# A change to a kernel

A Trainium2 kernel in Tile for eight cores. Each change is traced through the code before it is run; then its result is given, and at the end why.

## The inputs

From the reference program:

~~~python
D_MODEL = 1024
BATCH = 1
SEQ = 128
DEPTH = 2
DEC_BATCH = 1
DEC_SEQ = 1024
PAST_LEN = 256
GRID_W = 64
N_MIXERS = 2
N_HYENA = (DEPTH + 1) // 2
N_MLA = DEPTH // 2
EPS = 1e-6
HY_WIDTH = D_MODEL
SHORT_CONV = 3
FILTER_BANDS = 16
FILTER_EMB = 1 + 2 * FILTER_BANDS
FILTER_HIDDEN = 64
FAST_DECAY_PCT = 0.3
SLOW_DECAY_PCT = 1.5
DECAY_TARGET = 1e-2
N_HEADS = 16
Q_LORA = 384
KV_LORA = 256
QK_NOPE = 64
QK_ROPE = 32
V_HEAD = 64
ROPE_THETA = 10000.0
Q_BLOCK = 128
MLA_IN = Q_LORA + KV_LORA + QK_ROPE + N_HEADS * V_HEAD
kernel_name = 'hybrid_hyena_mla_diffusion_step'
_drawn_inputs = setup_float32
def setup_float32(seed: int = 0) -> dict:
    key = jax.random.key(0)
    ks = iter(jax.random.split(key, 40))
    f32 = jnp.float32
    def nrm(shape, s=1.0):
        return jax.random.normal(next(ks), shape, f32) * s
    D = D_MODEL
    return {
        'x_prompt': nrm((BATCH, SEQ, D)),
        'x_sample': nrm((DEC_BATCH, DEC_SEQ, D)),
        'cache_ckv': nrm((DEC_BATCH, N_MLA, PAST_LEN, KV_LORA)),
        'cache_kpe': nrm((DEC_BATCH, N_MLA, PAST_LEN, QK_ROPE)),
        'c': nrm((DEC_BATCH, D)),
        'c_ctx': nrm((D,)),
        'norm_w': 1.0 + nrm((DEPTH, D), 0.02),
        'ada_w': nrm((DEPTH, D, 3 * D), 0.5 * D ** -0.5),
        'ada_b': nrm((DEPTH, 3 * D), 0.02),
        'hy_w_in': nrm((N_HYENA, D, 4 * HY_WIDTH), D ** -0.5),
        'hy_conv_w': nrm((N_HYENA, SHORT_CONV, 3 * HY_WIDTH), 0.5),
        'hy_conv_b': nrm((N_HYENA, 3 * HY_WIDTH), 0.02),
        'hy_f_w1': nrm((N_HYENA, FILTER_EMB, FILTER_HIDDEN), FILTER_EMB ** -0.5),
        'hy_f_b1': nrm((N_HYENA, FILTER_HIDDEN), 0.02),
        'hy_f_freq': 1.0 + nrm((N_HYENA, FILTER_HIDDEN), 0.1),
        'hy_f_w2': nrm((N_HYENA, FILTER_HIDDEN, FILTER_HIDDEN), FILTER_HIDDEN ** -0.5),
        'hy_f_b2': nrm((N_HYENA, FILTER_HIDDEN), 0.02),
        'hy_f_w3': nrm((N_HYENA, FILTER_HIDDEN, 2 * HY_WIDTH), FILTER_HIDDEN ** -0.5),
        'hy_f_bias': nrm((N_HYENA, HY_WIDTH), 0.1),
        'hy_w_out': nrm((N_HYENA, HY_WIDTH, D), HY_WIDTH ** -0.5),
        'mla_w_in': nrm((N_MLA, D, MLA_IN), D ** -0.5),
        'mla_q_norm': 1.0 + nrm((N_MLA, Q_LORA), 0.02),
        'mla_w_qb': nrm((N_MLA, Q_LORA, N_HEADS * (QK_NOPE + QK_ROPE)), Q_LORA ** -0.5),
        'mla_kv_norm': 1.0 + nrm((N_MLA, KV_LORA), 0.02),
        'mla_w_kvb': nrm((N_MLA, KV_LORA, N_HEADS * (QK_NOPE + V_HEAD)), KV_LORA ** -0.5),
        'mla_w_o': nrm((N_MLA, N_HEADS * V_HEAD, D), (N_HEADS * V_HEAD) ** -0.5),
        'final_norm': 1.0 + nrm((D,), 0.02),
    }
def setup_float32(seed=0):
    import zlib
    import numpy as np
    out = dict(_drawn_inputs(seed))
    spreads = {}
    factors = {'cache_ckv': 8.0,
     'cache_kpe': 8.0,
     'norm_w': 2.977,
     'hy_conv_b': 8.0,
     'hy_f_b1': 8.0,
     'hy_f_freq': 8.0,
     'hy_f_b2': 8.0,
     'hy_f_bias': 3.347,
     'mla_q_norm': 8.0,
     'mla_kv_norm': 7.321,
     'final_norm': 7.588}
    for name, (base, spread) in spreads.items():
        noise = np.random.default_rng([zlib.crc32(name.encode()), seed]).standard_normal(out[name].shape)
        drawn = base * np.exp(spread * noise) if base else spread * noise
        out[name] = __import__('jax').numpy.asarray(drawn.astype(out[name].dtype))
    for name, factor in factors.items():
        out[name] = (out[name] * factor).astype(out[name].dtype)
    return out
def setup_inputs():
    return {k: jnp.asarray(v).astype(jnp.bfloat16) for k, v in setup_float32(0).items()}
~~~

## The kernel

This version passes the check below. Parts that the changes do not touch are left out, as marked.

~~~python
import math
import ml_dtypes
import numpy as np
import concourse.bass as bass
from concourse import mybir
from concourse.kernels.custom_comms.operand import get_peer_info
from concourse.libnrt import PhysicalAddress, logical_to_physical_core_id
from concourse.kernels.custom_comms.mesh import tile_mesh_allgather_device, tile_mesh_alltoall_device
AF = mybir.ActivationFunctionType
ALU = mybir.AluOpType
AX = mybir.AxisListType
BF = mybir.dt.bfloat16
H = mybir.dt.float16
# ... lines 14 to 26 left out
def _consts():
# ... lines 28 to 46 left out
    P = np.stack(
        [
            np.cos(angp(k)) / 16.0,
            np.sin(angp(ks)) / 16.0,
            (np.cos(angp(k)) * wp).T,
            (np.sin(angp(ks)) * wp).T,
# ... lines 53 to 62 left out
    P = np.concatenate([P, ex[None]])
# ... lines 64 to 66 left out
    def feats(L):
        f32 = np.float32
        tt = np.linspace(0.0, 1.0, L, dtype=f32)[:, None]
        w = (f32(2.0 * math.pi / L) * np.arange(L, dtype=f32))[:, None]
        bands = np.linspace(1e-4, 15, 16, dtype=f32)[None, :]
        z = np.concatenate([tt, np.cos(bands * w), -np.sin(bands * w)], axis=-1).astype(np.float32)
        return z.T
    z = np.concatenate([feats(1024), feats(128)], axis=1)
    z0 = z.astype(bf16)
    z1 = (z - z0.astype(np.float32)).astype(bf16)
    z2 = (z - z0.astype(np.float32) - z1.astype(np.float32)).astype(bf16)
    c["ZF"] = np.concatenate([z0, z1, z2], axis=0)
    mx = math.log(1e-2) / 0.3
    mn = math.log(1e-2) / 1.5
    d = np.abs(np.linspace(mn, mx, 1024, dtype=np.float32)).reshape(8, 128)
    tt = np.concatenate([np.linspace(0.0, 1.0, 1024, dtype=np.float32), np.linspace(0.0, 1.0, 128, dtype=np.float32)])
    c["DC"] = np.exp(-tt[None, None, :] * d[:, :, None]).astype(np.float16)
    inv = (10000.0 ** (-np.arange(0, 16, 2, dtype=np.float32) / 16.0)).astype(np.float32)
    tok = np.arange(1024)
    ar = (tok // 64)[:, None] * inv
    ac = (tok % 64)[:, None] * inv
# ... lines 88 to 94 stand in the diff
    for r in range(8):
        own[r, :, :, 16:80] = cs[:, :, r * 64 : r * 64 + 64].transpose(1, 0, 2)
        own[r, :, :, 80:144] = cs[:, :, 512 + r * 64 : 576 + r * 64].transpose(1, 0, 2)
    c["CO"] = own
    return c
def kernel(tc, ins, outs):
    nc = tc.nc
    V, S, T, P = nc.vector, nc.scalar, nc.tensor, nc.gpsimd
    C = {k: nc.inline_tensor(v, name="cst" + k) for k, v in _consts().items()}
    pid = nc.partition_id()
    c128 = bass.ds(pid * 128, 128)
    c16 = bass.ds(pid * 16, 16)
    c64a = bass.ds(pid * 64, 64)
    c64b = bass.ds(pid * 64 + 512, 64)
    with tc.sbuf_pool(name="main", bufs=1) as sb:
        def tl(shape, dt, name):
            return sb.tile(shape, dt, name=name)
        s1cm = tc.sbuf_pool(name="ph1", bufs=1)
# ... lines 113 to 118 left out
        IH = tl([128, 128], H, "IH")
# ... lines 120 to 139 left out
        def late_loads():
# ... lines 141 to 143 left out
            for t_ in range(2):
                nc.sync.dma_start(
                    out=coT[64 + 32 * t_ : 96 + 32 * t_], in_=C["CO"][bass.ds(pid, 1), :, t_, :].rearrange("a p t -> (a p) t")
# ... lines 147 to 151 left out
        def tab(nm):
            t_ = s1.tile([128, 4, 4, 512], H, name=nm, tag="tab", bufs=2)
            nc.sync.dma_start(out=t_[:], in_=C[nm][:])
            return t_
# ... lines 156 to 174 left out
        ident = IH[:]
# ... lines 176 to 186 left out
        x1T = tl([128, 8, 144], H, "x1T")
        mods = tl([128, 2, 2, 24], F32, "mods")
        A = tl([128, 2, 2, 8], F32, "A")
# ... lines 190 to 192 left out
        big = tl([128, 4, 8, 144], H, "big")
        with tc.psum_pool(name="ps1", bufs=8) as ps:
            def pb(shape, dt, name):
                return ps.tile(shape, dt, name=name, tag="b")
# ... lines 197 to 199 left out
            sc = tl([128, 8, 2], H, "sc")
            S.activation(
                sc[:].rearrange("p k c -> p c k"), vecs[:, 0:16].rearrange("p (c k) -> p c k", c=2), AF.Silu
            )
            def ada_mine(l):
                pa = pb([128, 3, 2], F32, "pa")
                for b in range(3):
                    for k in range(8):
                        T.matmul(
                            pa[:, b, :], lhsT=adaw[l][:, k, b * 128 : (b + 1) * 128], rhs=sc[:, k, :],
# ... lines 210 to 213 left out
                V.tensor_tensor(out=am[:], in0=pa[:], in1=ab.unsqueeze(2).to_broadcast([128, 3, 2]), op=ALU.add)
# ... lines 215 to 220 left out
            def ada_mods(l):
                agv = ag[l][:].rearrange("p r (b c) -> p r b c", b=3)
                for cnd in range(2):
# ... lines 224 to 226 left out
                    V.scalar_tensor_tensor(
                        out=A[:, l, cnd, :], in0=mods[:, l, cnd, 8:16], scalar=1.0,
                        in1=vecs[:, rows["nw"] + 8 * l : rows["nw"] + 8 * l + 8], op0=ALU.add, op1=ALU.mult,
# ... lines 230 to 244 left out
            def sq(a):
                jk = s1.tile([128, 1024], BF, name="jk", bufs=1)
                S.activation(jk[:], xr(a), AF.Square, scale=1.0 / 32, accum_out=ss[:, a : a + 1])
                P.tensor_tensor(out=ss[:, a : a + 1], in0=ss[:, a : a + 1], in1=epsc[:], op=ALU.add)
                P.tensor_tensor(out=rr[:, a : a + 1], in0=ss[:, a : a + 1], in1=mhalf[:], op=ALU.pow)
            def nt(a):
                xh[a] = s1.tile([128, 1024], H, name="xh", bufs=2)
                V.tensor_scalar(xh[a][:], xr(a), rr[:, a : a + 1], None, op0=ALU.mult)
                pxs[a] = pb([128, 8, 128], H, "px")
                for k in range(8):
                    T.transpose(pxs[a][:, k, :], xh[a][:, k * 128 : (k + 1) * 128], ident)
# ... lines 256 to 267 left out
            def La(i, b):
                o, w = zc[i]
                S.activation(hd[:, o : o + w], pf[i][:, 0:w], AF.Identity, scale=fv[:, 3:4], bias=fv[:, b : b + 1])
            def Lv(i):
                o, w = zc[i]
                V.tensor_scalar(nn[:, o : o + w], hd[:, o : o + w], M, -M, op0=ALU.add, op1=ALU.add)
                V.tensor_tensor(out=hd[:, o : o + w], in0=hd[:, o : o + w], in1=nn[:, o : o + w], op=ALU.subtract)
            def L1s(i):
                o, w = zc[i]
                S.activation(nn[:, o : o + w], hd[:, o : o + w], AF.Sin, scale=6.283185)
                S.activation(hq[:, 0, o : o + w], hd[:, o : o + w], AF.Sin, scale=6.283185)
# ... lines 279 to 281 left out
            def L2s(i):
                o, w = zc[i]
                S.activation(h2[:, o : o + w], hd[:, o : o + w], AF.Sin, scale=6.283185)
# ... lines 285 to 288 left out
            def hhv(h, i):
                o, w = zc[i]
                oo = o if o < 1024 else 1028
                V.tensor_tensor(out=hh[:, h, oo : oo + w], in0=pf["h", h, i][:, 0:w], in1=dec[:, o : o + w], op=ALU.mult)
            def habs(h):
                jk = s1.tile([128, 1024], BF, name="jk", bufs=1)
                S.activation(jk[:], hh[:, h, 0:1024], AF.Abs, accum_out=nrm[:, h : h + 1])
                jk = s1.tile([128, 1024], BF, name="jk", bufs=1)
                S.activation(jk[:, 0:128], hh[:, h, 1028:1156], AF.Abs, accum_out=nrm[:, 2 + h : 3 + h])
            def hfold(h):
                for j, op in enumerate((ALU.add, ALU.subtract)):
# ... lines 300 to 338 left out
            def mkwins(sl):
                for k in range(8):
                    V.tensor_scalar(wins[:, k, sl, :], win[:, k, sl, :], A[:, 0, 0, k : k + 1], None, op0=ALU.mult)
            bias = tl([128, 4], F32, "bias")
            def mkbias(bs):
                pbi = pb([128, 2], F32, "pbi")
                for i, b in enumerate(bs):
# ... lines 346 to 349 left out
                for i, b in enumerate(bs):
                    V.tensor_copy(out=bias[:, b : b + 1], in_=pbi[:, i : i + 1])
# ... lines 352 to 356 left out
            for c0, c1 in ((0, 1), (1025, 1027), (1155, 1156)):
                P.memset(u[:, :, c0:c1], 0.0)
# ... lines 359 to 366 left out
            def pev(b, i):
                o, w = zc[i]
                kw = dict(bias=bias[:, b : b + 1]) if o < 1024 else {}
                if b == 3:
                    oo = o if o < 1024 else 1026
                    S.activation(sgt[:, oo : oo + w], pf[b, i][:, 0:w], AF.Silu, **kw)
                else:
                    d = u[:, b, (1 + o if o < 1024 else 1027) :][:, 0:w]
                    S.activation(d, pf[b, i][:, 0:w], AF.Identity, **kw)
            def conv(b, out, m):
                S.activation(out, u[:, b, 1:1155], AF.Identity, scale=vec("cw1", b), bias=vec("cb", b))
                for j in (0, 2):
                    V.scalar_tensor_tensor(
                        out=out, in0=u[:, b, j : j + 1154], scalar=vec("cw%d" % j, b), in1=out, op0=ALU.mult, op1=ALU.add
                    )
                if m is not None:
                    V.tensor_tensor(out=m, in0=m, in1=out, op=ALU.mult)
# ... lines 384 to 388 left out
            V.tensor_scalar(fv[:, 3:4], fv[:, 1:2], 1.0 / (2 * math.pi), None, op0=ALU.mult)
            V.tensor_tensor(out=fv[:, 4:5], in0=fv[:, 0:1], in1=fv[:, 3:4], op=ALU.mult)
            V.tensor_tensor(out=fv[:, 5:6], in0=fv[:, 2:3], in1=fv[:, 3:4], op=ALU.mult)
            La(0, 4), La(1, 4), La(2, 4), ev(8), Lv(0), Lv(1), pev(1, 0), L1s(0), Lv(2), L1s(1), L1s(2)
            for k in range(8):
                P.tensor_scalar(
                    hT[:, k, 1024:1152], hT[:, k, 1024:1152], A[:, 0, 1, k : k + 1], mods[:, 0, 1, k : k + 1],
                    op0=ALU.mult, op1=ALU.add,
# ... lines 397 to 408 left out
            for k in range(8):
                P.tensor_scalar(wins[:, k, 0, :], win[:, k, 0, :], A[:, 0, 0, k : k + 1], None, op0=ALU.mult)
# ... lines 411 to 417 left out
            V.tensor_scalar(nrm[:, 0:4], nrm[:, 0:4], 16.0, None, op0=ALU.mult)
            V.tensor_scalar(nrm[:, 4:6], nrm[:, 1:4:2], -1.0, None, op0=ALU.mult)
            dg = s1.tile([128, 6, 128], H, name="dg")
            for i in range(6):
                V.tensor_scalar(dg[:, i, :], ident, nrm[:, i : i + 1], None, op0=ALU.mult)
            conv(1, cvv, z)
            for a in range(2):
                V.tensor_tensor(
                    out=uv[:, a, :], in0=z[:, 0:512], in1=z[:, 1023:511:-1], op=(ALU.add, ALU.subtract)[a]
# ... lines 427 to 432 left out
            for i in range(4):
# ... lines 434 to 442 left out
                S.copy(out=ffT[:, i], in_=p[:])
# ... lines 444 to 455 left out
            S.copy(out=e512[:], in_=pe[:])
# ... lines 457 to 459 left out
            def spectrum(gs):
                for g, src, par, ri, edge in gs:
                    p = pb([128, 4, 128], F32, "pf")
                    for i in range(4):
                        for kt in range(4):
                            T.matmul(
                                p[:, i, :], lhsT=TH[:, g, kt, i * 128 : (i + 1) * 128], rhs=ffT[:, src, kt, :],
                                start=(kt == 0), stop=(kt == 3 and edge is None),
                            )
                        if edge is not None:
                            T.matmul(p[:, i, :], lhsT=sgn, rhs=e512[:, edge, :], start=False, stop=True)
                    S.copy(out=HH[:, par, ri], in_=p[:])
# ... lines 472 to 480 left out
            for i in range(2):
                p = pb([128, 4, 128], H, "pf")
                for j in range(4):
                    T.transpose(p[:, j, :], uv[:, i, j * 128 : (j + 1) * 128], ident)
# ... lines 485 to 487 left out
            T.transpose(p[:], z[:, 1026:1154], ident)
# ... lines 489 to 493 left out
            S.copy(out=Hp[:, 0:2, :], in_=p[:])
# ... lines 495 to 502 left out
            S.copy(out=Zp[:], in_=pz[:])
            Yp = s1.tile([128, 4, 128], H, name="Yp")
            P.tensor_tensor(out=Yp[:, 2, :], in0=Zp[:, 0, :], in1=Hp[:, 0, :], op=ALU.mult)
            P.tensor_tensor(out=Yp[:, 3, :], in0=Zp[:, 1, :], in1=Hp[:, 1, :], op=ALU.mult)
            P.tensor_tensor(out=Yp[:, 0, :], in0=Yp[:, 2, :], in1=Yp[:, 3, :], op=ALU.subtract)
            P.tensor_tensor(out=Yp[:, 2, :], in0=Zp[:, 0, :], in1=Hp[:, 1, :], op=ALU.mult)
            P.tensor_tensor(out=Yp[:, 3, :], in0=Zp[:, 1, :], in1=Hp[:, 2, :], op=ALU.mult)
            P.tensor_tensor(out=Yp[:, 1, :], in0=Yp[:, 2, :], in1=Yp[:, 3, :], op=ALU.add)
# ... lines 511 to 513 left out
            m1 = s1.tile([128, 2, 512], H, name="m1", tag="xh", bufs=2)
            m2 = s1.tile([128, 2, 512], H, name="m2", tag="xh", bufs=2)
            def forward(g, src, par, ri):
                p = pb([128, 4, 128], F32, "pf")
                for i in range(4):
                    for kt in range(4):
                        T.matmul(
                            p[:, i, :], lhsT=TF[:, g, kt, i * 128 : (i + 1) * 128], rhs=uvT[:, src, kt, :],
                            start=(kt == 0), stop=(kt == 3),
                        )
                S.copy(out=ZZ[:, par, ri, :], in_=p[:].rearrange("p i c -> p (i c)"))
            def product(par):
                for ci, m_ in ((0, m1), (1, m2)):
                    h_ = HH[:, par] if (ci == 0 or par == 1) else HB[:]
                    V.tensor_tensor(
                        out=m_[:], in0=h_.rearrange("p r i c -> p r (i c)"),
                        in1=ZZ[:, par, ci, :].unsqueeze(1).to_broadcast([128, 2, 512]), op=ALU.mult,
# ... lines 531 to 533 left out
                V.tensor_tensor(out=yv[:, 1, :], in0=m1[:, 1, :], in1=m2[:, 0, :], op=ALU.add)
# ... lines 535 to 539 left out
            for src, n_, o in ((xoA, 80, 0), (xoB, 64, 80)):
                px = pb([128, 8, 80], BF, "px")
                for k in range(8):
                    T.transpose(px[:, k, 0:n_], src[:, k * 128 : (k + 1) * 128], identb[0:n_, 0:n_])
                pxs[o] = px
            V.tensor_tensor(
                out=snd[:, :, 0:16], in0=pyp[:].rearrange("p (r t) -> p r t", r=8),
                in1=sgt[:, 1026:1154].rearrange("p (r t) -> p r t", r=8), op=ALU.mult,
# ... lines 548 to 550 left out
            for j in range(2):
                for dst, (ri, g) in ((pQ, ((1, 1), (0, 2))[j]), (pP, ((0, 0), (1, 3))[j])):
                    for mt in range(4):
                        T.matmul(
                            dst[:], lhsT=YY[:, j, ri, mt, :], rhs=TI[:, g, mt, :],
# ... lines 556 to 558 left out
            last_act = S.copy(out=Qs[:], in_=pQ[:])
            yy = s1.tile([128, 2, 512], H, name="yy", tag="uvT")
            for h in range(2):
                yo = yy[:, 0, :] if h == 0 else yy[:, 1, ::-1]
                V.tensor_tensor(out=yo, in0=pP[:], in1=Qs[:], op=(ALU.add, ALU.subtract)[h])
                V.tensor_tensor(
                    out=snd[:, :, 16 + 64 * h : 80 + 64 * h], in0=yy[:, h, :].rearrange("p (r t) -> p r t", r=8),
                    in1=sgt[:, 512 * h : 512 * h + 512].rearrange("p (r t) -> p r t", r=8), op=ALU.mult,
                )
            tile_mesh_alltoall_device(tc, rcv[:], snd[:], replica_groups=G8)
            for src, n_, o in ((xoA, 80, 0), (xoB, 64, 80)):
                V.tensor_copy(out=xoT[:, :, o : o + n_], in_=pxs[o][:, :, 0:n_])
            ada_mods(1)
            for i, (l, c0) in enumerate(((0, 16), (1, None), (1, 0), (1, 16))):
                for cnd, o, w in ((1, 0, 16), (0, 16, 128)):
                    src = A[:, 1, cnd, :] if c0 is None else mods[:, l, cnd, c0 : c0 + 8]
                    (S.copy if i in (2, 3) else V.tensor_copy)(
                        out=big[:, i, :, o : o + w], in_=src.unsqueeze(2).to_broadcast([128, 8, w])
                    )
        s1cm.__exit__(None, None, None)
        latecm = tc.sbuf_pool(name="late", bufs=1)
        late = latecm.__enter__()
        def tl2(shape, dt, name):
            return late.tile(shape, dt, name=name)
# ... lines 583 to 586 left out
        for t_ in (csT[0:1, 0, 0:1], wmg[0:1, 0, 0:1]):
            V.tensor_copy(out=t_, in_=rcv[0:1, 0, 0:1])
# ... lines 589 to 592 left out
        sg2 = tl2([128, 8, 144], H, "sg2")
        groups = ((0, 80), (80, 64))
        gb = tl2([80, 1024], H, "gb")
        gall = tl2([128, 1024], H, "gall")
        x1t = tl2([80, 1024], H, "x1t")
        K = tl2([128, 2, 1408], H, "K")
        Q = tl2([128, 2, 1152], H, "Q")
# ... lines 600 to 607 left out
        P.tensor_copy(out=wrk[:, :, 0:32], in_=wmi[:, :, 640:672])
        for g in range(2):
            P.tensor_scalar(wr4[:, :, g, 0, :], kv4[:, :, g, 1, :], -1.0, None, op0=ALU.mult)
            P.tensor_copy(out=wr4[:, :, g, 1, :], in_=kv4[:, :, g, 0, :])
        f2 = lambda t_: t_[:].rearrange("p s t -> p (s t)")
        f3 = lambda t_: t_[:].rearrange("p r s t -> p r (s t)")
        cccm = tc.collective(replica_groups=G8, shared_outs=[f3(kvg), f3(qg)], sems=2)
        cc = cccm.__enter__()
        P.memset(VV[:, :, 1:3, :], 1.0)
        P.memset(K[32:64, 1, :], 0.0)
        P.memset(Q[32:64, 1, :], 0.0)
# ... lines 619 to 624 left out
        P.tensor_copy(out=wqn[:].rearrange("p k (h c) -> p k h c", h=2), in_=wq4[:, :, :, 0:64])
        for h in range(2):
            c0 = 64 - 64 * h
            P.tensor_copy(out=wqr[:, 0, :, c0 : c0 + 32], in_=wq4[:, :, h, 64:96])
            for g in range(2):
                P.tensor_scalar(
                    wqr[:, 1, :, c0 + 16 * g : c0 + 16 * g + 8], wq4[:, :, h, 72 + 16 * g : 80 + 16 * g], -1.0, None,
                    op0=ALU.mult,
                )
                P.tensor_copy(
                    out=wqr[:, 1, :, c0 + 16 * g + 8 : c0 + 16 * g + 16], in_=wq4[:, :, h, 64 + 16 * g : 72 + 16 * g]
                )
        S.preload_act_table_set("natural_log_exp_and_others")
        s2cm = tc.sbuf_pool(name="ph2", bufs=1)
        s2 = s2cm.__enter__()
        pscm = tc.psum_pool(name="ps2", bufs=1)
        ps = pscm.__enter__()
        ps3 = []
        BUFS = {"s": 3, "x": 3, "v": 2}
        def pb(shape, dt, name, tag="s"):
            if ps3:
                return ps3[0].tile(shape, dt, name=name, tag="v" if tag == "v" else "g", bufs=2 if tag == "v" else 1)
            return ps.tile(shape, dt, name=name, tag=tag, bufs=BUFS[tag])
# ... lines 648 to 651 left out
        V.tensor_copy(out=cT[:], in_=p[:])
# ... lines 653 to 655 left out
        V.tensor_copy(out=K[64:96, 0, 1024:1280], in_=p[64:96, :])
        V.tensor_copy(out=K[0:32, 1, 1024:1280], in_=p[64:96, :])
        xa = s2.tile([128, 8, 144], H, name="xa")
        sq = s2.tile([128, 8, 144], BF, name="sq")
        pss = pb([128, 144], F32, "pss", "v")
        def ssum(mp):
            for k in (2 * mp, 2 * mp + 1):
                T.matmul(pss[:], lhsT=ones, rhs=sq[:, k, :], start=(k == 0), stop=(k == 7))
        for mp in range(4):
            p = pb([128, 2, 144], F32, "po", "x")
            ms = slice(2 * mp, 2 * mp + 2)
            for i in range(2):
                for k in range(8):
                    T.matmul(
                        p[:, i, :], lhsT=wout[:, k, (2 * mp + i) * 128 : (2 * mp + i + 1) * 128], rhs=rcv[:, k, :],
                        start=(k == 0), stop=(k == 7),
                    )
            if mp:
                ssum(mp - 1)
            xg = s2.tile([128, 2, 144], H, name="xg", bufs=2)
            V.tensor_tensor(out=xg[:], in0=p[:], in1=big[:, 0, ms, :], op=ALU.mult)
            V.tensor_tensor(out=x1T[:, ms, :], in0=xg[:], in1=xoT[:, ms, :], op=ALU.add)
# ... lines 678 to 683 stand in the diff
        r1 = s2.tile([128, 144], F32, name="r1")
# ... lines 685 to 690 stand in the diff
            V.tensor_tensor(
                out=h2h[hf][:], in0=xa[:, ms, :], in1=r1b[:].unsqueeze(1).to_broadcast([128, 4, 144]), op=ALU.mult
            )
            V.tensor_tensor(out=h2h[hf][:], in0=h2h[hf][:], in1=big[:, 2, ms, :], op=ALU.add)
        gg = s2.tile([128, 8, 144], F32, name="gg")
        tg = s2.tile([128, 8, 144], F32, name="tg")
        def gate(mp):
            p = pb([128, 2, 144], F32, "po", "x")
            for i in range(2):
                m = 2 * mp + i
                mm(p[:, i, :], lambda k: wmg[:, k, m * 128 : (m + 1) * 128])
# ... lines 702 to 710 stand in the diff
        mineq = s2.tile([128, 3, 144], H, name="mineq")
        def mm(p, w):
            for k in range(8):
                T.matmul(p, lhsT=w(k), rhs=h2h[k // 4][:, k % 4, :], start=(k == 0), stop=(k == 7))
        if True:
            lat, rl = {}, {}
            def lat_mm(key, c0, nt, tag):
                lat[key] = pb([128, nt, 144], F32, "po", tag)
                for i in range(nt):
                    mm(lat[key][:, i, :], lambda k: wmi[:, k, c0 + i * 128 : c0 + (i + 1) * 128])
                sq_ = s2.tile([128, nt, 144], BF, name="sq" + key)
                S.activation(sq_[:], lat[key][:], AF.Square)
                return sq_
            def lat_norm(key, sq_, nt, out):
                pr = pb([128, 144], F32, "po", "v")
                for i in range(nt):
                    T.matmul(pr[:], lhsT=ones, rhs=sq_[:, i, :], start=(i == 0), stop=(i == nt - 1))
                r = s2.tile([128, 144], F32, name="r" + key)
                rstd(r[:], pr[:], 128 * nt)
                for i in range(nt):
                    V.scalar_tensor_tensor(
                        out=out[:, i, :], in0=lat[key][:, i, :], scalar=vec(key, i), in1=r[:], op0=ALU.mult, op1=ALU.mult
                    )
            sqq = lat_mm("qn", 0, 3, "s")
            sqk = lat_mm("kn", 384, 2, "x")
            lat_norm("qn", sqq, 3, mineq)
            n1 = cc.remote_dma_broadcast_einops(f3(qg), f2(mineq), remote_sem=cc.sems[1], repeat="R p f -> S p R f")
            p = pb([128, 144], F32, "po", "x")
            mm(p[64:128, :], lambda k: wrk[:, k, :])
            lat_norm("kn", sqk, 2, minek)
            k1 = s2.tile([128, 144], F32, name="k1")
            V.tensor_tensor(out=k1[64:128], in0=p[64:128], in1=coT[64:128], op=ALU.mult)
            V.tensor_copy(out=minek[64:96, 2, :], in_=k1[96:128])
            V.tensor_tensor(out=minek[64:96, 2, :], in0=k1[64:96], in1=minek[64:96, 2, :], op=ALU.add)
            n0 = cc.remote_dma_broadcast_einops(f3(kvg), f2(minek), remote_sem=cc.sems[0], repeat="R p f -> S p R f")
            gate(0), gate(1), gate(2)
            cc.wait_inc(cc.sems[1], n1, acquire=[f3(qg)])
            cc.wait_inc(cc.sems[0], n0, acquire=[f3(kvg)])
        cccm.__exit__(None, None, None)
        ya1 = tl2([64, 8, 1024], BF, "ya1")
        for t_ in (wo[0:1, 0, 0:1], fnb[0:1, 0:1]):
# ... lines 752 to 767 stand in the diff
                P.tensor_tensor(out=wog[:, k, :], in0=wo[:, k, :], in1=gall[:], op=ALU.mult)
        o2 = [tl2([128, 8, w], H, "o2%d" % i) for i, (o, w) in enumerate(groups)]
        s3 = late
        stg = s3.tile([128, 3, 128], H, name="stg")
        def ksl(slot, o, w):
            if o < 1024:
                return kvg[:, o // 128 : (o + w) // 128, slot, 16:144]
            if o < 1280:
                return cT[:, slot, o - 1024 : o - 1024 + w]
            return stg[:, slot, o - 1280 : o - 1280 + w]
        def kexp(parts, tag):
            p = pb([128, 512], F32, "pt", tag)
            o0 = parts[0][0]
            w0 = sum(w for _, w in parts)
            for o, w in parts:
                for k in range(2):
                    T.matmul(
                        p[:, o - o0 : o - o0 + w], lhsT=wkn[:, k, :], rhs=ksl(k, o, w), start=(k == 0), stop=(k == 1)
                    )
            return p, o0, w0
        def kput(pk, h, eng):
            p, o0, w0 = pk
            r = slice(64 * h, 64 * h + 64)
            if eng is S:
                S.copy(out=K[r, h, o0 : o0 + w0], in_=p[r, 0:w0])
            else:
                V.tensor_copy(out=K[r, h, o0 : o0 + w0], in_=p[r, 0:w0])
        def krope(h):
            p0 = 64 - 64 * h
            E_ = P if h else V
            E_.tensor_copy(
# ... lines 799 to 804 stand in the diff
            c0, cw = qsl[o]
# ... lines 806 to 813 stand in the diff
                p = pb([96, 512], F32, "pt", "s")
                for k in range(3):
                    T.matmul(
                        p[:, 0:w], lhsT=wqr[:, j, k, :], rhs=qg[:, :, k, c0 : c0 + cw], start=(k == 0), stop=(k == 2)
                    )
                if o < 1024:
                    V.tensor_tensor(out=qt1[:, j, :], in0=p[:], in1=csT[:, j, o : o + w], op=ALU.mult)
            for h in range(2):
                p0 = 64 - 64 * h
                if o < 1024:
                    (P if o else V).tensor_tensor(
                        out=Q[p0 : p0 + 32, h, o : o + w], in0=qt1[p0 : p0 + 32, 0, :], in1=qt1[p0 : p0 + 32, 1, :],
# ... lines 826 to 832 stand in the diff
            p = pb([128, 4, 2, 64], F32, "pt", "s")
            for i, kt in enumerate(kts):
                for k in range(2):
                    T.matmul(
# ... lines 837 to 844 stand in the diff
        tiles.insert(8, None)
# ... lines 846 to 901 stand in the diff
                dst = o2[0][:, q0 // 64 : (q0 + qw) // 64, 16:80]
            else:
                dst = o2[1][:, (q0 - 512) // 64 : (q0 - 512 + qw) // 64, :]
            nr = qw // dst.shape[2]
            V.tensor_tensor(
                out=dst[n0 : n0 + 64], in0=po[n0 : n0 + 64, c0 : c0 + qw].rearrange("p (r t) -> p r t", r=nr),
                in1=den[n0 : n0 + 64, 0:qw].rearrange("p (r t) -> p r t", r=nr), op=ALU.mult,
            )
        def pv(i):
            if tiles[i] is None:
                po = pb([128, 256], F32, "pv", "v")
                for h in range(2):
                    T.matmul(
                        po[:, 128 * h : 128 * h + 128], lhsT=VV[:, 10, 2 * h : 2 * h + 2, :], rhs=eT[:, i % 4, h, :],
                        start=True, stop=True,
                    )
                return lambda: [norm(po, 128 * h, h, 1024, 128) for h in range(2)]
            h, qt = tiles[i]
            j = qt % 4
            if j == 0:
                blkpo[h, qt // 4] = pb([128, 512], F32, "pv", "v")
            po = blkpo[h, qt // 4]
            for kt in range(10):
                T.matmul(
                    po[:, 128 * j : 128 * j + 128], lhsT=VV[:, kt, 2 * h : 2 * h + 2, :], rhs=eT[:, i % 4, kt, :],
                    start=(kt == 0), stop=(kt == 9),
                )
            return (lambda: norm(po, 0, h, 512 * (qt // 4), 512)) if j == 3 else None
        for o in (0, 512):
            qexp(o, 512), qrope(o, 512)
        V.tensor_copy(
            out=stg[:].rearrange("p j (r t) -> p j r t", r=8), in_=kvg[:, :, :, 0:16].rearrange("p r j t -> p j r t")
        )
        krope(0), krope(1)
        pk = [kexp(((0, 512),), "x"), kexp(((512, 512),), "x"), kexp(((1024, 256), (1280, 128)), "x")]
        kput(pk[0], 0, S), kput(pk[1], 0, V), kput(pk[2], 0, S)
        kput(pk[0], 1, S), kput(pk[1], 1, V), kput(pk[2], 1, S)
        pscm.__exit__(None, None, None)
        pscm = tc.psum_pool(name="ps3", bufs=1)
        ps3.append(pscm.__enter__())
        eS = late.tile([128, 3, 1280], H, name="eS", tag="csT")
        eT = sb.tile([128, 4, 10, 128], H, name="eT", tag="wmi")
        LAG = 4
        sides = {
# ... lines 946 to 970 stand in the diff
        og = [s3.tile([128, 8, w], H, name="og%d" % gi) for gi, (o, w) in enumerate(groups)]
        ya = [wout[0:80], ya1[:]]
        yb = [s3.tile([w, 1024], BF, name="y%d" % gi) for gi, (o, w) in enumerate(groups)]
        jk = s3.tile([80, 1024], BF, name="jk")
        x2 = s3.tile([80, 1024], F32, name="x2")
        sts = [s3.tile([w, 2], F32, name="sts%d" % gi) for gi, (o, w) in enumerate(groups)]
        a2a = "R P S F -> S P R F"
        with tc.collective(
            replica_groups=G8, shared_outs=[r2[0][:], r2[1][:], ya[0], ya[1]], sems=4
        ) as cc:
            def send(gi):
                n = cc.remote_dma_broadcast_einops(r2[gi][:], o2[gi][:], remote_sem=cc.sems[gi], rearrange=a2a)
                cc.wait_inc(cc.sems[gi], n, acquire=[r2[gi][:]])
            def to_first(slot, dst, src):
                for arm in tc.SwitchCoreId([E.Pool], n=256):
                    rank = arm.logical % 8
# ... lines 987 to 994 left out
                    if rank == 0:
                        cc.wait_inc(cc.sems[slot], sum(m.bit_count() for m in masks[1:]), acquire=[dst])
                    else:
                        cc.remote_dma(
                            dst[:, rank], src, remote_sem=cc.sems[slot], pid=pas[0].pnc, routing_id=pas[0].rid,
                            dma_engine_mask=masks[rank],
                        )
            def store(*pieces):
                for arm in tc.SwitchCoreId([E.SP], n=256):
                    if arm.logical % 8 == 0:
                        for dst, own, got in pieces:
                            dv = dst.rearrange("(r p) d -> p r d", r=8)
                            nc.sync.dma_start(out=dv[:, 0], in_=own)
                        for dst, own, got in pieces:
                            dv = dst.rearrange("(r p) d -> p r d", r=8)
                            nc.sync.dma_start(out=dv[:, 1:8], in_=got[:, 1:8])
            def ogate(gi):
                o, w = groups[gi]
                V.tensor_tensor(out=og[gi][:], in0=r2[gi][:], in1=sg2[:, :, o : o + w], op=ALU.mult)
            def rms(gi, parts):
                w = groups[gi][1]
                t_ = sts[gi]
                for src, c_, a_ in parts:
                    S.activation(jk[0:w, c_], src, AF.Square, scale=1.0 / 32, accum_out=t_[:, a_ : a_ + 1])
                if len(parts) == 2:
                    V.tensor_tensor(out=t_[:, 0:1], in0=t_[:, 0:1], in1=t_[:, 1:2], op=ALU.add)
                S.activation(t_[:, 0:1], t_[:, 0:1], AF.Ln, bias=epsc[0:w])
                S.activation(t_[:, 1:2], t_[:, 0:1], AF.Exp, scale=-0.5)
            w0 = groups[0][1]
            pf0 = s3.tile([80, 1024], H, name="pf0", tag="pf")
            pw = {}
            def t0_mm(n_):
                c_ = slice(n_ * 512, (n_ + 1) * 512)
                pw[n_] = pb([w0, 512], F32, "pw", "v")
                for k in range(8):
                    T.matmul(pw[n_][:], lhsT=og[0][:, k, :], rhs=wo[:, k, c_], start=(k == 0), stop=(k == 7))
            def t0_res(n_):
                c_ = slice(n_ * 512, (n_ + 1) * 512)
                V.tensor_tensor(out=x2[:, c_], in0=pw[n_][:], in1=gb[:, c_], op=ALU.mult)
                V.tensor_tensor(out=x2[:, c_], in0=x2[:, c_], in1=x1t[:, c_], op=ALU.add)
            def states():
                for d, (slot, cw) in enumerate(((0, 128), (1, 128), (2, 32))):
                    p0 = 64 if slot == 2 else 0
                    p = pb([128, 128], H, "pt")
                    T.transpose(p[:, 0:cw], stg[p0 : p0 + cw, slot, :], ident[p0 : p0 + cw, p0 : p0 + cw])
                    sto = s3.tile([128, 128], BF, name="sto%d" % d)
                    V.tensor_copy(out=sto[:, 0:cw], in_=p[:, 0:cw])
                    if slot < 2:
                        nc.sync.dma_start(out=outs[2][0, 0][:, slot * 128 : (slot + 1) * 128], in_=sto[:])
                    else:
                        nc.sync.dma_start(out=outs[3][0, 0], in_=sto[:, 0:32])
            def t0_norm():
                for n_ in range(2):
                    c_ = slice(512 * n_, 512 * n_ + 512)
# ... lines 1049 to 1063 stand in the diff
                    start=(k % 4 == 0), stop=False,
                )
            states()
            t0_res(0)
            ogate(1)
            t0_res(1)
            t0_norm()
            to_first(2, ya[0], yb[0][:])
            for n_ in range(2):
                for k in range(8):
                    T.matmul(
                        p1[n_], lhsT=og[1][:, k, :], rhs=wog[:, k, n_ * 512 : n_ * 512 + 512],
                        start=False, stop=(k == 7),
                    )
            store(
                (outs[1][0][0:512, :], yb[0][16:80, :], ya[0][16:80]), (outs[0][0], yb[0][0:16, :], ya[0][0:16])
            )
            pf1 = s3.tile([64, 1024], H, name="pf1", tag="pf")
            for n_ in range(2):
                c_ = slice(512 * n_, 512 * n_ + 512)
                V.tensor_tensor(out=pf1[:, c_], in0=p1[n_], in1=fnb[0:64, c_], op=ALU.mult)
            rms(1, [(p1[n_], slice(512 * n_, 512 * n_ + 512), n_) for n_ in range(2)])
            V.tensor_scalar(yb[1][:], pf1[:], sts[1][:, 1:2], None, op0=ALU.mult)
# ... lines 1087 to 1092 left out
~~~

## The check

Each version is built for the chip and then run in the instruction-level simulator with its race detector on. The run must end, and the outputs must be finite and agree with the reference within bounds. A version can fail by a data race, a semaphore race, a deadlock, NaN or inf, wrong values, a read of memory that it has not written, or a refusal by the build. The simulator fills memory that was never written with NaN and refuses most reads of bytes that still belong to an earlier tile. Tile gives a tile its slot at its first write; tiles of one tag take their slots in the order in which the code first writes them, while other ready work may be reordered; a deadlock over slots is found when the kernel is built.

## Change 1, to the kernel above

~~~diff
--- before.py
+++ after.py
@@ -88,7 +88,7 @@
     a32 = np.concatenate([ar, ar, ac, ac], axis=1).T
     cs = np.stack([np.cos(a32), np.sin(a32)]).astype(np.float32)
     csr = np.zeros((96, 2, 1024), np.float32)
-    csr[0:32] = csr[64:96] = cs.transpose(1, 0, 2)
+    csr[0:32] = csr[64:96] = cs.transpose(1, 0, 2) / -math.sqrt(96.0)
     c["CS"] = csr
     own = np.zeros((8, 32, 2, 144), np.float32)
     own[:, :, 0, 0:16] = 1.0
@@ -678,6 +678,16 @@
             S.activation(sq[:, ms, :], x1T[:, ms, :], AF.Square)
             V.tensor_tensor(out=xa[:, ms, :], in0=x1T[:, ms, :], in1=big[:, 1, ms, :], op=ALU.mult)
         ssum(3)
+        def grow(dst, o, w, h):
+            p = pb([128, 4, 128], F32, "po", "s")
+            for j in range(4):
+                T.matmul(p[0:w, j, :], lhsT=big[:, 3, 4 * h + j, o : o + w], rhs=ident, start=True, stop=True)
+            return lambda: S.copy(out=dst[:, h * 512 : (h + 1) * 512], in_=p[0:w].rearrange("p j c -> p (j c)"))
+        def xrow():
+            p = pb([128, 8, 128], H, "po", "s")
+            for k in range(8):
+                T.transpose(p[0:80, k, :], x1T[:, k, 0:80], ident)
+            return lambda: S.copy(out=x1t[:], in_=p[0:80].rearrange("p k c -> p (k c)"))
         def rstd(out, p, n):
             S.activation(out, p, AF.Ln, scale=1.0 / n, bias=epsc[:])
             S.activation(out, out, AF.Exp, scale=-0.5)
@@ -685,6 +695,8 @@
         r1b = s2.tile([128, 144], H, name="r1b")
         S.activation(r1[:], pss[:], AF.Ln, scale=1.0 / 1024, bias=epsc[:])
         S.activation(r1b[:], r1[:], AF.Exp, scale=-0.5)
+        for f in [grow(gall, 16, 128, 0), grow(gall, 16, 128, 1), xrow()]:
+            f()
         h2h = [s2.tile([128, 4, 144], H, name="h2%d" % hf) for hf in range(2)]
         for hf in range(2):
             ms = slice(4 * hf, 4 * hf + 4)
@@ -702,9 +714,14 @@
             S.copy(out=gg[:, 2 * mp : 2 * mp + 2, :], in_=p[:])
         def gate_max():
             P.tensor_scalar(tg[:], gg[:], -80.0, None, op0=ALU.max)
+        mone = s2.tile([128, 8], F32, name="mone")
+        P.memset(mone[:], -1.0)
         def gate_fin(i):
-            S.activation(tg[:], tg[:], AF.Ln if i == 1 else AF.Exp, **(dict(bias=1.0) if i == 1 else dict(scale=-1.0)))
-            if i == 2:
+            if i == 0:
+                S.activation(tg[:], tg[:], AF.Exp, scale=-1.0)
+                P.tensor_scalar(tg[:], tg[:], 1.0, None, op0=ALU.add)
+            else:
+                P.tensor_tensor(out=tg[:], in0=tg[:], in1=mone[:].unsqueeze(2).to_broadcast([128, 8, 144]), op=ALU.pow)
                 P.tensor_tensor(out=sg2[:], in0=tg[:], in1=gg[:], op=ALU.mult)
         minek = s2.tile([128, 3, 144], H, name="minek")
         P.memset(minek[:, 2, :], 0.0)
@@ -752,16 +769,6 @@
             V.tensor_copy(out=t_, in_=minek[0:1, 1, 0:1])
         nc.sync.dma_start(out=wo[:], in_=ins["mla_w_o"][0].rearrange("(k p) n -> p k n", p=128))
         nc.sync.dma_start(out=fnb[:], in_=ins["final_norm"][:].partition_broadcast(128))
-        def grow(dst, o, w, h):
-            p = pb([128, 4, 128], F32, "po", "s")
-            for j in range(4):
-                T.matmul(p[0:w, j, :], lhsT=big[:, 3, 4 * h + j, o : o + w], rhs=ident, start=True, stop=True)
-            S.copy(out=dst[:, h * 512 : (h + 1) * 512], in_=p[0:w].rearrange("p j c -> p (j c)"))
-        def xrow():
-            p = pb([128, 8, 128], H, "po", "s")
-            for k in range(8):
-                T.transpose(p[0:80, k, :], x1T[:, k, 0:80], ident)
-            S.copy(out=x1t[:], in_=p[0:80].rearrange("p k c -> p (k c)"))
         wog = late.tile([128, 8, 1024], H, name="wog", tag="wmg")
         def fold(*ks):
             for k in ks:
@@ -799,6 +806,7 @@
                 out=K[p0 : p0 + 32, h, 0:1024].rearrange("p (r t) -> p r t", r=8), in_=kvg[64:96, :, 2, 16:144]
             )
             E_.tensor_copy(out=K[p0 : p0 + 32, h, 1280:1408], in_=stg[64:96, 2, :])
+        scale = 1.0 / math.sqrt(96.0)
         qt1 = s2.tile([96, 2, 512], H, name="qt1")
         qsl = {0: (16, 64), 512: (80, 64), 1024: (0, 16)}
         def qexp(o, w):
@@ -806,8 +814,8 @@
             p = pb([128, 512], F32, "pt", "x")
             for k in range(3):
                 T.matmul(p[:, 0:w], lhsT=wqn[:, k, :], rhs=qg[:, :, k, c0 : c0 + cw], start=(k == 0), stop=(k == 2))
-            S.copy(out=Q[0:64, 0, o : o + w], in_=p[0:64, 0:w])
-            S.copy(out=Q[64:128, 1, o : o + w], in_=p[64:128, 0:w])
+            S.activation(Q[0:64, 0, o : o + w], p[0:64, 0:w], AF.Copy, scale=-scale)
+            S.activation(Q[64:128, 1, o : o + w], p[64:128, 0:w], AF.Copy, scale=-scale)
         def qrope(o, w):
             c0, cw = qsl[o]
             for j in range(2 if o < 1024 else 1):
@@ -826,7 +834,7 @@
                         op=ALU.add,
                     )
                 else:
-                    V.tensor_copy(out=Q[p0 : p0 + 32, h, o : o + w], in_=p[p0 : p0 + 32, 0:w])
+                    V.tensor_scalar(Q[p0 : p0 + 32, h, o : o + w], p[p0 : p0 + 32, 0:w], -scale, None, op0=ALU.mult)
         wvv = wkv[:].rearrange("p k (h c) -> p k h c", h=2)
         def vexp(k0):
             kts = list(range(k0, min(k0 + 4, 11)))
@@ -837,8 +845,7 @@
                         p[:, i], lhsT=ksl(k, kt * 128, 128), rhs=wvv[:, k, :, 64:128], start=(k == 0), stop=(k == 1)
                     )
             S.copy(out=VV[:, k0 : k0 + len(kts), 0:4:3, :], in_=p[:, 0 : len(kts)])
-        scale = 1.0 / math.sqrt(96.0)
-        mx = s3.tile([128, 2, 18], F32, name="mx")
+        mx = s3.tile([128, 3, 18], F32, name="mx")
         nm = s3.tile([128, 18], F32, name="nm")
         KQ = [(0, 96), (0, 128)]
         tiles = [(h, 4 * g + j) for g in range(2) for h in range(2) for j in range(4)]
@@ -846,56 +853,51 @@
         col = lambda i: i if i < 9 else i + 1
         blkpo = {}
         sco = {}
-        def qkb(i):
+        KEYS = ((0, 512), (512, 512), (1024, 256))
+        def score(i, j):
+            p = ps3[0].tile([128, 512], F32, name="sc", tag="s", bufs=5)
+            sco[i, j] = p
             if tiles[i] is None:
-                b = ps3[0].tile([128, 256], F32, name="scb", tag="h", bufs=1)
-                sco[i] = (None, b)
                 for h in range(2):
                     lo, hi = KQ[h]
                     T.matmul(
-                        b[:, 128 * h : 128 * h + 128], lhsT=Q[lo:hi, h, 1024:1152], rhs=K[lo:hi, h, 1280:1408],
+                        p[:, 128 * h : 128 * h + 128], lhsT=Q[lo:hi, h, 1024:1152], rhs=K[lo:hi, h, 1280:1408],
                         start=True, stop=True,
                     )
                 return
-            b = ps3[0].tile([128, 256], F32, name="scb", tag="h", bufs=1)
-            sco[i] = (sco[i], b)
-            score(i, b[:], 1024)
-        def score(i, dst, k0):
             h, qt = tiles[i]
             lo, hi = KQ[h]
+            k0, kw = KEYS[j]
             T.matmul(
-                dst, lhsT=Q[lo:hi, h, qt * 128 : (qt + 1) * 128], rhs=K[lo:hi, h, k0 : k0 + dst.shape[1]],
-                start=True, stop=True,
+                p[:, 0:kw], lhsT=Q[lo:hi, h, qt * 128 : (qt + 1) * 128], rhs=K[lo:hi, h, k0 : k0 + kw], start=True, stop=True
             )
-        def qka(i):
-            if tiles[i] is None:
-                return
-            sco[i] = ps3[0].tile([128, 1024], F32, name="sca", tag="sc", bufs=2)
-            for k0 in (0, 512):
-                score(i, sco[i][:, k0 : k0 + 512], k0)
         def soft(i):
-            a, b = sco[i]
             c = col(i)
             e = eS[:, i % 3, :]
-            if a is None:
-                V.tensor_reduce(mx[:, 0, c : c + 2], b[:].rearrange("p (n w) -> p n w", n=2), AX.X, ALU.max)
-                V.tensor_scalar(nm[:, c : c + 2], mx[:, 0, c : c + 2], -scale, None, op0=ALU.mult)
-                parts, nb = [(b[:, 128 * j : 128 * j + 128], 128 * j, 128, c + j) for j in range(2)], 2
+            if tiles[i] is None:
+                p = sco[i, 0]
+                V.tensor_reduce(nm[:, c : c + 2], p[:, 0:256].rearrange("p (n w) -> p n w", n=2), AX.X, ALU.min)
+                parts, nb = [(p[:, 128 * j : 128 * j + 128], 128 * j, 128, c + j) for j in range(2)], 2
             else:
-                V.tensor_reduce(mx[:, 0, c : c + 1], a[:], AX.X, ALU.max)
-                V.tensor_reduce(mx[:, 1, c : c + 1], b[:], AX.X, ALU.max)
-                V.tensor_scalar(
-                    nm[:, c : c + 1], mx[:, 0, c : c + 1], mx[:, 1, c : c + 1], -scale, op0=ALU.max, op1=ALU.mult
+                for j, (k0, kw) in enumerate(KEYS):
+                    V.tensor_reduce(mx[:, j, c : c + 1], sco[i, j][:, 0:kw], AX.X, ALU.min)
+                V.scalar_tensor_tensor(
+                    out=nm[:, c : c + 1], in0=mx[:, 0, c : c + 1], scalar=mx[:, 1, c : c + 1], in1=mx[:, 2, c : c + 1],
+                    op0=ALU.min, op1=ALU.min,
                 )
-                parts, nb = [(b[:], 1024, 256, c), (a[:], 0, 1024, c)], 10
+                parts, nb = [(sco[i, j][:, 0:kw], k0, kw, c) for j, (k0, kw) in enumerate(KEYS)], 10
             for src, k0, kw, cc_ in parts:
-                S.activation(e[:, k0 : k0 + kw], src, AF.Exp, scale=scale, bias=nm[:, cc_ : cc_ + 1])
+                S.activation(e[:, k0 : k0 + kw], src, AF.Exp, scale=-1.0, bias=nm[:, cc_ : cc_ + 1])
             nc.sync.dma_start_transpose(out=eT[:, i % 4, 0:nb, :], in_=e[:, 0 : 128 * nb])
         def norm(po, c0, h, q0, qw):
             n0, d0 = (0, 64) if h == 0 else (64, 0)
             den = s3.tile([128, 512], F32, name="den", tag="den", bufs=2)
             S.activation(den[n0 : n0 + 64, 0:qw], po[d0 : d0 + 64, c0 : c0 + qw], AF.Ln)
             S.activation(den[n0 : n0 + 64, 0:qw], den[n0 : n0 + 64, 0:qw], AF.Exp, scale=-1.0)
+            late_v.append(lambda: norm_v(po, den, c0, h, q0, qw))
+        late_v = []
+        def norm_v(po, den, c0, h, q0, qw):
+            n0 = 0 if h == 0 else 64
             if q0 == 1024:
                 dst = o2[0][:, :, 0:16]
             elif q0 < 512:
@@ -946,25 +948,26 @@
             0: [lambda: vexp(0)],
             1: [lambda: vexp(4)],
             2: [lambda: vexp(8)],
-            3: [lambda: grow(gall, 16, 128, 0)],
-            4: [lambda: grow(gall, 16, 128, 1)],
-            5: [lambda: qexp(1024, 128), lambda: fold(0, 1)],
-            6: [lambda: qrope(1024, 128)],
-            7: [lambda: gate(3), gate_max, lambda: fold(2, 3, 4, 5)],
-            8: [lambda: gate_fin(0)],
-            9: [lambda: gate_fin(1)],
-            10: [lambda: gate_fin(2), lambda: fold(6, 7)],
-            11: [lambda: grow(gb, 0, 80, 0)],
-            12: [lambda: grow(gb, 0, 80, 1)],
-            13: [xrow],
+            3: [lambda: gate(3), gate_max],
+            4: [lambda: gate_fin(0)],
+            5: [lambda: qexp(1024, 128)],
+            6: [lambda: qrope(1024, 128), lambda: gate_fin(1)],
+            8: [lambda: fold(0, 1, 2, 3, 4, 5, 6, 7)],
+            9: [lambda: grow(gb, 0, 80, 0)()],
+            10: [lambda: grow(gb, 0, 80, 1)()],
         }
         for i in range(17):
-            qka(i)
+            score(i, 0)
+            if tiles[i]:
+                score(i, 1)
             fin = pv(i - LAG) if i >= LAG else None
             for f in sides.get(i, ()):
                 f()
-            qkb(i)
+            if tiles[i]:
+                score(i, 2)
             soft(i)
+            while late_v:
+                late_v.pop(0)()
             if fin:
                 fin()
         r2 = [s3.tile([128, 8, w], H, name="r2%d" % gi) for gi, (o, w) in enumerate(groups)]
@@ -1049,15 +1052,21 @@
                     P.tensor_tensor(out=pf0[:, c_], in0=x2[:, c_], in1=fnb[0:w0, c_], op=ALU.mult)
                 rms(0, [(x2[:, 512 * n_ : 512 * n_ + 512], slice(512 * n_, 512 * n_ + 512), n_) for n_ in range(2)])
                 V.tensor_scalar(yb[0][:], pf0[:], sts[0][:, 1:2], None, op0=ALU.mult)
+            while late_v:
+                late_v.pop(0)()
             send(0)
             for i in range(17 - LAG, 17):
                 fin = pv(i)
+            while late_v:
+                late_v.pop(0)()
             fin()
+            while late_v:
+                late_v.pop(0)()
             send(1)
             ogate(0)
             t0_mm(0), t0_mm(1)
-            p1t = ps3[0].tile([64, 1024], F32, name="p1", tag="sc", bufs=2)
-            p1 = [p1t[:, 512 * n_ : 512 * n_ + 512] for n_ in range(2)]
+            p1t = [ps3[0].tile([64, 512], F32, name="p1", tag="s", bufs=5) for n_ in range(2)]
+            p1 = [t_[:] for t_ in p1t]
             for k in range(8):
                 T.matmul(
                     p1[k // 4][:, (k % 4) * 128 : (k % 4 + 1) * 128], lhsT=x1T[:, k, 80:144], rhs=ident,
~~~

### Trace

1. Hunks, in order:
 - `csr` divided by `-math.sqrt(96.0)`, which alters the table CS.
 - `grow`, `xrow` moved up; each now returns its `S.copy` as a closure (PSUM tag "s").
 - Early calls fill `gall` and `x1t`.
 - New `mone` [128,8] F32; `gate_fin` cut to two stages, with `pow` on GpSimd.
 - Old definitions removed.
 - `scale` moved up; `qexp` and `qrope` write Q times `-scale`.
 - `mx` becomes [128,3,18].
 - `score`/`soft` use 512-column PSUM tiles, tag "s", bufs=5, in place of "sc" and "h".
 - `norm` split, `norm_v` deferred through `late_v`.
 - Side schedule and loop reordered; drains added near `send`; `p1` becomes two tiles of tag "s".

2. Rotary table. `cs` is [2,32,1024], its transpose [32,2,1024], the shape of `csr[0:32]`. `own` is filled from `cs` itself, not from `csr`, so the key side (`coT`, read in `k1`) stays unscaled. The printed reader of `csT` is the `qt1` product, for `o < 1024`. Cos and sin carry the same factor, so their sum in Q carries -1/√96 exactly once.

3. Is every row of Q scaled once?
 - Head 0: rows 0:64 from `qexp` with `scale=-scale`; rows 64:96 from rope.
 - Head 1: rows 64:128 from `qexp`, 0:32 from rope, 32:64 from `P.memset(Q[32:64, 1, :], 0.0)`.
 - Columns 1024:1152 take the `else` arm, `V.tensor_scalar(..., -scale, None, op0=ALU.mult)`, not `csT`.

 So each score equals -s/√96 of the raw score. `scale` is bound before the first call of `qexp`. A ScalarE Copy with an immediate scale is `func(scale*in+bias)`, and the Trainium skill, "ScalarE: Activation LUTs", lists copy among the functions in every table set, so the preloaded set holds it.

4. Softmax sign. `nm` is the minimum of the negated scores, that is, -max(s)/√96. `AF.Exp, scale=-1.0, bias=nm` gives exp(s/√96 - max), at most 1. For a normal tile, the three reductions write `mx[:, 0..2, c]`, and `scalar_tensor_tensor` takes [128,1] operands, all from partition 0, hence one quadrant. For the prompt tile, the reduction of [128,2,128] writes `nm[:, 8:10]`; `col` sends i=9 to 10 and i=16 to 17, inside 18. No column is read before it is written.

5. PSUM in `ps3`: "s" 5 × 2 KiB, "g" 1 bank, "v" 2 banks, 8 in total. The largest "g" user is 512 F32 columns, one bank. No other tag remains: "sc" and "h" are gone from the printed code, and `pb` maps to "v" or "g". That fills all 8 banks exactly.

6. Can the five score slots jam? Trip 0 takes slots 0,1,2. Trip 1 takes 3,4, then its third tile needs slot 0, which is freed by the first Exp of `soft(0)`. That Exp waits for `mx[:,2]`, hence for `score(0,2)`, which is already placed. At i=8 only one tile is taken, because `if tiles[i]` is false for None (tuples such as (0, 0) are true). The last trip's tiles are freed by `soft(16)`, after which two `p1` tiles take slots. Every wait points back to an earlier trip, so no cycle forms.

7. Early `grow`/`xrow`. `ps2` has "s" with 3 buffers. The list expression issues three matmul groups, each a first write of one "s" tile, then the three copies run. Three live tiles fit three slots; the next "s" user printed, `lat_mm("qn")`, waits for one of these copies, none of which depends on it. Inputs: `big[:, 3]` is filled by the i=3 copies of the first phase; `x1T` is complete after mp=3. Shapes: [128,80] transposes to [80,128] in H, matching the input dtype; 8×128 H is 2 KiB. `gall` and `x1t` exist from the `tl2` lines. Whether an unseen line shares their tag is not shown.

8. `wog` has tag "wmg". `gate(3)`, the last printed reader of `wmg`, is now at trip 3 and `fold` at trip 8, so the slot passes on after that reader. `fold` reads `gall`, written in step 7, and `wo`, whose DMA precedes the loop. `gb` comes at trips 9 and 10 through `grow(...)()`, so the returned copy does run; its reader `t0_res` is later. `x1t` is read there too, filled in step 7.

9. Gate arithmetic. Trip 3: `tg = max(gg,-80)`. Trip 4: exp(-tg), at most about 5.5e34, finite in F32, then +1. Trip 6 takes `gate_fin(1)`: power -1 through a stride-0 broadcast of `mone`, which `P.memset` writes, then times `gg` into `sg2`. All operands are in SBUF, as GpSimd requires; the same `pow` form appears in `sq`. No call with argument 2 remains, and the product is g·sigmoid(g), as before.

10. Deferred `norm_v`: does a PSUM "v" slot come back in time? 
 - pv(0) to pv(3), trips 4-7, use slot 0; the trip-7 fin queues, and trip 8 drains after `soft(8)`. 
 - pv(4) at trip 8 takes slot 1; its fin at trip 11 drains at trip 12. 
 - pv(8) at trip 12 takes slot 0, already drained; its two norms queue after trip 12's drain and drain at trip 13. 
 - pv(9) at trip 13 needs slot 1, drained at 12. 
 - The trip-16 fin queues into the loop's end and the `while` before `send(0)` drains it; pv(13) then takes the prompt's slot. 

 `den`, bufs=2, follows the same count: at most two are pending (the prompt pair). Rows written by the Exp, `n0:n0+64`, are the rows `norm_v` reads.

11. Sends. `o2[0]` needs head blocks (0,0), (1,0) and the prompt, drained at trips 8, 12 and 13. `o2[1]` needs (0,1) and (1,1), drained before `send(0)` and before `send(1)`. The last `fin` comes from pv(16) and is not None. The lambda binds the call's own parameters, so it cannot mix heads. No semaphore line is altered.

12. Side order against readers: vexp(8) at trip 2, first `VV` read at trip 4; `qexp(1024)`/`qrope(1024)` at 5 and 6, prompt score at 8. `p1[n_]` is one bank each; `start=(k % 4 == 0)` clears that bank's bits once, later columns overwrite, then the `og[1]` group adds.

13. Weighing: no fault followed from any place. SBUF growth, before padding, is 32 B for `mone` and 72 B for `mx`. The riskiest new access is `norm_v`'s late read of `po`, closed by the drain after `soft(i)` one trip before slot reuse. A pass is expected; the residue is in unseen tags and space.

Verdict before the run: it passes the check (chance of passing: 86 in 100).

### Result

The version passed the check.

## Why change 1 passed

A near version was refused by the build:

~~~text
AssertionError: tensor_tensor on nc.gpsimd: divide with in0 dt.float32, in1 dt.float32 and out dt.float16 has no Pool-engine datapath: with a floating-point out the Pool engine runs only pow, or add, subtract and mult on floating-point inputs (neuron-cc: NCC_IBIR766 "the Pool engine only supports pow/add/subtract/mult for float TensorTensor", or NCC_IXCG966 / NCC_IXCG083 when in0 is a 32- or 64-bit integer); use nc.vector.tensor_tensor
~~~

From that version to this one:

~~~diff
--- before.py
+++ after.py
@@ -715,4 +715,6 @@
         def gate_max():
             P.tensor_scalar(tg[:], gg[:], -80.0, None, op0=ALU.max)
+        mone = s2.tile([128, 8], F32, name="mone")
+        P.memset(mone[:], -1.0)
         def gate_fin(i):
             if i == 0:
@@ -720,5 +722,6 @@
                 P.tensor_scalar(tg[:], tg[:], 1.0, None, op0=ALU.add)
             else:
-                P.tensor_tensor(out=sg2[:], in0=gg[:], in1=tg[:], op=ALU.divide)
+                P.tensor_tensor(out=tg[:], in0=tg[:], in1=mone[:].unsqueeze(2).to_broadcast([128, 8, 144]), op=ALU.pow)
+                P.tensor_tensor(out=sg2[:], in0=tg[:], in1=gg[:], op=ALU.mult)
         minek = s2.tile([128, 3, 144], H, name="minek")
         P.memset(minek[:, 2, :], 0.0)
~~~

The place most easily broken is the reciprocal in `gate_fin`, where GpSimd must finish the gate by itself. The version writes `P.tensor_tensor(out=tg[:], in0=tg[:], in1=mone[:].unsqueeze(2).to_broadcast([128, 8, 144]), op=ALU.pow)` and then multiplies by `gg` into `sg2`. The near version wrote `P.tensor_tensor(out=sg2[:], in0=gg[:], in1=tg[:], op=ALU.divide)`, and the build refused exactly that: "divide with in0 dt.float32, in1 dt.float32 and out dt.float16 has no Pool-engine datapath".

The deciding rule comes from the message: in a `tensor_tensor` with a floating-point output the Pool engine runs only `pow`, or add, subtract and mult on floating-point inputs. Pow and mult are both on that list. The same pow form already stands in `sq`, on `ss` and `mhalf`, with its result in `rr`.

The exponent is -1.0 in every read element, because `P.memset(mone[:], -1.0)` fills [128, 8] and the broadcast repeats it over 144 columns. The base is 1 + exp(-max(gg, -80)), at least 1 and at most about 5.5e34, so the reciprocal is finite and the product is g·sigmoid(g). The simulator run accepted it; a chip run was not run.

The trace in hindsight. The forecast was right. Step 9 holds the deciding access: it names the pow through `mone`, its memset, and `sq` as the precedent. It tested operand memory but not which operations GpSimd accepts beyond that precedent; the message supplies the rule.

The words "drained at trips 8, 12 and 13" in step 11 hold on a recount. `fin()` runs after the trip's drain, so head block (1,0), finished by pv(7) at trip 11, drains at 12 and the prompt at 13, but (0,0), finished by pv(3) at trip 7, drains at 8. The words "The trip-16 fin queues" in step 10 hold too: trip 16 runs pv(12), and `tiles[12]` is (0, 7), so j=3 and a fin is returned. 

The pass settles the doubt about tags and space.

To carry over. When elementwise work on GpSimd is rewritten, check each ALU operation against what that engine accepts for the operands' dtypes, besides checking that every operand is in SBUF and written first.
